# A change to a kernel

A Trainium2 kernel in Tile. Each change is traced through the code before it is run; then its result is given, and at the end why.

## The inputs

From the reference program:

~~~python
D_MODEL = 1024
BATCH = 1
SEQ = 256
DEPTH = 2
N_A = DEPTH // 2
N_B = DEPTH - N_A
MEM_LEN = 256
MEM_HEADS = 4
MEM_DH = D_MODEL // (2 * MEM_HEADS)
MEM_WIDTH = MEM_HEADS * MEM_DH
GLA_HEADS = 4
GLA_DV = D_MODEL // (2 * GLA_HEADS)
GLA_DK = GLA_DV // 2
GLA_QK = GLA_HEADS * GLA_DK
GLA_V = GLA_HEADS * GLA_DV
GLA_RANK = 16
GLA_TAU = 16.0
GLA_CHUNK = 64
NSA_HEADS = 8
NSA_GROUPS = 2
NSA_HPG = NSA_HEADS // NSA_GROUPS
NSA_DH = D_MODEL // (2 * NSA_HEADS)
NSA_WIDTH = NSA_HEADS * NSA_DH
KV_WIDTH = NSA_GROUPS * NSA_DH
CMP_BLOCK = 32
CMP_STRIDE = 16
CMP_HIDDEN = 256
SEL_BLOCK = 64
SEL_TOPN = 16
WINDOW = 512
Q_BLOCK = 128
FFN_DIM = ((8 * D_MODEL // 3 + 127) // 128) * 128
CONV_WIDTH = 3
EPS = 1e-6
A_PROJ = 2 * GLA_QK + 2 * GLA_V + GLA_RANK + MEM_WIDTH
B_PROJ = NSA_WIDTH + 3 * NSA_HEADS + MEM_WIDTH
SHARED_KV_PROJ = 6 * KV_WIDTH
F32 = jnp.float32
DEPTH_2 = 1
CHUNK = 64
N_META = 16
D_MIX = D_MODEL
D_ATTN = D_MIX // 2
HEAD_DIM = 64
D_POOL = D_MIX - D_ATTN
def setup_inputs(seed=0):
    out = dict(first_inputs(seed))
    for name, value in second_inputs(seed + 1).items():
        if name != "x":
            out[name + "_2"] = value
    return out
def setup_inputs(seed=0):
    import zlib
    import numpy as np
    out = dict(_drawn_inputs(seed))
    spreads = {}
    factors = {'g_mem': 8.0,
     'conv_b': 7.468,
     'a_b_alpha': 8.0,
     'a_g_head': 5.127,
     'g_kv': 8.0,
     'pe_k': 8.0,
     'pe_v': 2.681,
     'q_norm_w_2': 6.156,
     'k_norm_w_2': 8.0}
    for name, (base, spread) in spreads.items():
        noise = np.random.default_rng([zlib.crc32(name.encode()), seed]).standard_normal(out[name].shape)
        drawn = base * np.exp(spread * noise) if base else spread * noise
        out[name] = __import__('jax').numpy.asarray(drawn.astype(out[name].dtype))
    for name, factor in factors.items():
        out[name] = (out[name] * factor).astype(out[name].dtype)
    return out
~~~

## The kernel

This version passes the check below. Parts that the changes do not touch are left out, as marked.

~~~python
import numpy as np
import concourse.bass as bass
import concourse.tile as tile
from concourse import mybir
FT = mybir.dt.float32
FR = mybir.dt.float32r
I32 = mybir.dt.int32
U8 = mybir.dt.uint8
AF = mybir.ActivationFunctionType
OP = mybir.AluOpType
AX = mybir.AxisListType
PSUM = bass.MemoryType.PSUM
D, T, KD, META, LT, FF, NF = 1024, 256, 8, 16, 272, 2816, 22
# ... lines 14 to 23 stand in the diff
    return _blk(name, l, [(c0, 128)])
def _half(name, l, c0):
    return [_blk(name, l, [(c0, 512)])]
def _down(name, l, m):
# ... lines 28 to 35 left out
def _consts():
    c = {}
    i = np.arange(128)
    c["ident"] = np.eye(128, dtype=np.float32)
    c["ones"] = np.ones((128, 128), np.float32)
    c["blk"] = (i[:, None] // 64 == i[None, :] // 64).astype(np.float32)
    c["msuf"] = (i[:, None] > i[None, :]).astype(np.float32)
    lv, mk = [], []
    for s in (64, 32, 16, 8, 4, 2, 1):
        j, t = i[:, None], i[None, :]
        same = j // (2 * s) == t // (2 * s)
# ... lines 47 to 53 stand in the diff
    c["gmask"] = np.concatenate(mk, 1)
    t, s = i[:, None] + 128, np.arange(256)[None, :]
    c["dist"] = np.where(t >= s, t - s, 3.0e38).astype(np.float32)
    bc = []
    for tt in range(2):
        t = i[:, None, None, None] + 128 * tt
        j, g, n = np.arange(4)[None, :, None, None], np.arange(2)[None, None, :, None], np.arange(16)[None, None, None, :]
        d = t - (16 * n + 31)
        slope = 2.0 ** -(4.0 * g + j + 1.0)
        bc.append(np.where((d >= 0) & (n < 15), -slope * d, NEG).astype(np.float32).reshape(128, 128))
    c["distc"] = np.concatenate(bc, 1)
    c["hmask"] = (i[:, None] // 16 == np.arange(8)[None, :]).astype(np.float32)
    r = np.zeros((128, 128), np.float32)
# ... lines 67 to 70 left out
    c["four"] = (i[:, None] % 32 == np.arange(32)[None, :]).astype(np.float32)
    r = np.zeros((128, 128), np.float32)
    r[:16] = np.tile(np.eye(16, dtype=np.float32), (1, 8))
# ... lines 74 to 76 left out
GCONST = {k: CONST.pop(k) for k in ("msuf", "mlev", "mpre", "gmask")}
GMASK = GCONST.pop("gmask")
COFF, _o = {}, 0
for _k, _v in CONST.items():
    COFF[_k] = (_o, _v.shape[1])
    _o += _v.shape[1]
NCONST = _o
VOFF, _o = {}, 0
for _k, _n in (("g_mix0", 8), ("g_mix1", 8), ("g_ffn0", 8), ("g_ffn1", 8), ("g_mem0", 8), ("g_mem1", 8), ("g_kv", 8),
               ("g_final", 8), ("norm1", 8), ("norm2", 8), ("conv_w0", 66), ("conv_w1", 66), ("conv_b0", 22),
               ("conv_b1", 22), ("g_head", 1), ("qn", 1), ("kn", 1), ("pool_scale", 4), ("b_fg", 1), ("pe_k", 16),
               ("pe_v", 16)):
    VOFF[_k] = (_o, _n)
    _o += _n
NVEC = _o
class Ev:
    def __init__(self):
        self.t = None
class Slots:
    def __init__(self, tiles):
        self.free = [(0.0, i, t) for i, t in enumerate(tiles)]
        self.n = len(tiles)
class Op:
    def __init__(self, eng, dur, fn, lat=0.0, table=None):
        self.eng, self.dur, self.fn, self.lat, self.table = eng, dur, fn, lat, table
class Thread:
    def __init__(self, gen, prio, t, n):
        self.gen, self.prio, self.t, self.n, self.item, self.eng, self.done = gen, prio, t, n, None, None, Ev()
LNEXP, EXPTANH, SILU = "natural_log_exp_and_others", "exp_and_others", "silu_and_others"
TABLES = {"Exp": (LNEXP, EXPTANH), "Ln": (LNEXP,), "Silu": (SILU,), "Tanh": (EXPTANH,)}
LOAD, TICK = 1.3, 3.4
HOP = {"P": 0.2, "V": 0.13, "S": 0.17, "G": 0.17, "D": 0.1}
class Sched:
    def __init__(self, nc):
        self.nc, self.exp_set = nc, LNEXP
        self.at = dict.fromkeys("PVSGD", 0.0)
        self.threads, self.now, self.hop, self.n, self.table, self.busy = [], 0.0, 0.0, 0, None, {}
    def spawn(self, gen, prio=5):
        th = Thread(gen, prio, self.now + self.hop, self.n)
        self.n += 1
        self.threads.append(th)
        self.threads.sort(key=lambda x: (x.prio, x.n))
        self._advance(th, None)
        return th.done
    def set(self, ev):
        ev.t = self.now + self.hop
    def give(self, slots, tile):
        slots.free.append((self.now + self.hop, self.n, tile))
        self.n += 1
    def _advance(self, th, value):
        keep = self.now, self.hop
# ... lines 128 to 135 stand in the diff
            self.threads.remove(th)
        self.now, self.hop = keep
    def _settle(self):
        moved = True
        while moved:
            moved = False
            for th in list(self.threads):
                it = th.item
                if it is None or isinstance(it, Op):
                    continue
                if isinstance(it, Slots):
                    if it.free:
                        best = min(it.free, key=lambda f: f[:2])
                        it.free.remove(best)
                        if best[0] > th.t:
                            th.t, th.eng = best[0], None
# ... lines 152 to 154 left out
                evs = [it] if isinstance(it, Ev) else it
                if all(e.t is not None for e in evs):
                    last = max([e.t for e in evs], default=0.0)
                    if last > th.t:
                        th.t, th.eng = last, None
                    self._advance(th, None)
                    moved = True
    def tables(self, name):
# ... lines 163 to 176 stand in the diff
        while True:
            self._settle()
            best = None
            for th in self.threads:
                it = th.item
                if not isinstance(it, Op):
                    continue
                hop = 0.0 if th.eng is None or it.eng == th.eng in "PD" else HOP[th.eng]
                start = max(self.at[it.eng], th.t + hop)
                cost = start + (LOAD if it.table and self.table not in TABLES[it.table] else 0.0)
                if best is None or cost < best[0] - 1e-9:
                    best = (cost, start, th)
            if best is None:
                assert not self.threads, [(t.prio, t.gen.__name__, type(t.item)) for t in self.threads]
                return max(self.at.values())
            cost, start, th = best
# ... lines 193 to 201 stand in the diff
def _n(ap):
    n = 1
    for s in ap.shape[1:]:
        n *= s
    return n
class Eng:
    def __init__(self, name, eng):
        self.name, self.eng = name, eng
    def __getattr__(self, op):
        f = getattr(self.eng, op)
        def make(out, *a, **k):
            n = _n(out)
            table = None
            if self.name == "S":
                if op == "activation":
                    func = str(a[1]).split(".")[-1]
# ... lines 218 to 221 left out
            elif self.name == "V":
                if op == "tensor_reduce":
                    n = _n(a[0])
# ... lines 225 to 232 left out
            return Op(self.name, d, lambda: f(out, *a, **k), table=table)
# ... lines 234 to 236 left out
        self.ev, self.uses, self.hi, self.lo = Ev(), 0, None, None
# ... lines 238 to 256 left out
def _chunks(plan):
    out, n, size = [], 0, 0
    for i, b in enumerate(plan):
        m = sum(c for _, c in b[2])
        for k in range(b[3], b[4]):
            if n + m > size or n // PIECE != (n + m - 1) // PIECE:
                size, n = (256, PIECE, CHUNK)[min(len(out), 2)], 0
                out.append([0, []])
            out[-1][1].append((i, k, n, m))
# ... lines 266 to 278 left out
class Weights:
    def __init__(self, sch, plan, dram, dma, V, S, raw, hi, lo):
        self.sch, self.plan, self.dram, self.dma, self.V, self.S = sch, plan, dram, dma, V, S
        self.raw, self.hi, self.lo = raw, hi, lo
        self.chunks, tiles = [], [[] for _ in plan]
        for n, ts in _chunks(plan):
            parts = [Piece() for _ in range(0, n, PIECE)]
            for i, _, o, m in ts:
                parts[o // PIECE].uses += 1
                tiles[i].append((parts[o // PIECE], o % PIECE, m))
            self.chunks.append((n, parts, Ev()))
        self.blocks = list(zip(plan, tiles))[::-1]
# ... lines 291 to 301 left out
    def _load(self, dst, src, landed):
        yield self.dma(dst, src)
        self.sch.set(landed)
    def _cuts(self):
        for c in range(len(self.chunks)):
            yield self.chunks[c][2]
            n, parts, _, raw = self.chunks[c]
# ... lines 309 to 314 left out
    def _rest(self, p, raw, o, m, left):
        p.lo = yield self.lo
        yield self.V.tensor_sub(p.lo[:, :m], raw[:, o:o + m], p.hi[:, :m].bitcast(FT))
# ... lines 318 to 321 left out
    def get(self, b):
        have, tiles = self.blocks.pop()
        assert have == b, (have, b)
        return tiles
# ... lines 326 to 330 left out
class Set:
    def __init__(self, pair, n=KD, w=T):
        self.pair, self.hi, self.lo = pair, pair[0][:, :, :w], pair[1][:, :, :w]
        self.ev = [Ev() for _ in range(n)]
def body(tc, io):
# ... lines 336 to 338 left out
    V, S, G = Eng("V", nc.vector), Eng("S", nc.scalar), Eng("G", nc.gpsimd)
    P = nc.tensor
    spawn, give = sch.spawn, sch.give
# ... lines 342 to 344 left out
    def slots(pl, n, shape, name, dt=FT):
        return Slots([pl.tile(shape, dt, name=f"{name}{i}") for i in range(n)])
    def dma(dst, src, q=None):
        n = _n(dst) * 4.0 * dst.shape[0]
        return Op("D", 0.05 + n / 370e3, lambda: (q or nc.sync).dma_start(dst, src), lat=2.0)
    def mmcost(lhsT, rhs):
# ... lines 351 to 376 stand in the diff
    sets = Slots([(base.tile([128, KD, LT], FR, name=f"xh{i}"), base.tile([128, KD, LT], FR, name=f"xl{i}"))
                  for i in range(2)])
    heads = (base.tile([128, KD, T], FR, name="ch"), base.tile([128, KD, T], FR, name="cl"))
    x = base.tile([128, KD, T], FT, name="x")
    mem = base.tile([128, KD, T], FT, name="mem")
    meta = base.tile([128, KD, META], FT, name="meta")
    vec = base.tile([128, NVEC], FT, name="vec")
    cst = base.tile([128, NCONST], FT, name="cst")
    sqs = slots(base, 3, [128, LT], "sqt")
    sums = slots(base, 3, [128, T], "sum")
    norms = Slots([(base.tile([128, 2], FT, name=f"nt{i}"), base.tile([128, T], FT, name=f"nb{i}")) for i in range(3)])
    tiny = slots(base, 12, [128, 32], "tiny")
    diag = slots(base, 1, [128, 2, 128], "dg")
    rb2 = base.tile([128, LT], FT, name="rb2")
    gfn = base.tile([128, KD], FT, name="gfn")
# ... lines 392 to 394 left out
    def v3(t, a, n=None):
        n = n or 512 // a
        return t[:, :a * n].rearrange("p (a b) -> p a b", a=a)
    def C(name):
        o, n = COFF[name]
        return cst[:, o:o + n]
    def vcol(name, i=0):
        o, n = VOFF[name]
        return vec[:, o + i:o + i + 1]
    def vcols(name):
# ... lines 405 to 414 stand in the diff
            for i, (p, o, m) in enumerate(W.get(b)):
                kk = b[3] + i
                yield p.ev, st.ev[kk]
                wh, wl = p.hi[:, o:o + m], p.lo[:, o:o + m]
# ... lines 419 to 422 left out
    def mm3_tok(pss, blocks, st):
        n, k = sum(b[4] - b[3] for b in blocks), 0
        for b in blocks:
            for i, (p, o, m) in enumerate(W.get(b)):
# ... lines 427 to 443 left out
    def proj(b, st, nm, out, ev, scale=None, n=T, rb=None):
        bank = yield acc
        ps = bank[:sum(c for _, c in b[2]), :n]
        yield from mm3(ps, [b], st)
        p = out.shape[0]
        def th():
            yield nm.ev
            r = (nm.rb if rb is None else rb)[:p, :]
            if scale is None:
# ... lines 453 to 458 left out
    def proj_tok(blocks, st, nm, outs, ev):
        bk = []
        for _ in range(2):
            b = yield acc
            bk.append(b)
        n = outs[0].shape[1]
        yield from mm3_tok([b[:, :n] for b in bk], blocks, st)
        def th():
            yield nm.ev
            for tt in range(2):
                yield S.activation(outs[tt], bk[tt][:, :n], AF.Copy, scale=nm.rt[:, tt:tt + 1])
                give(acc, bk[tt])
            sch.set(ev)
        spawn(th(), 2)
    def split(src, hi, lo):
        yield S.copy(hi, src)
        yield V.tensor_sub(lo, src, hi.bitcast(FT))
    def scaled_split(src, g, hi, lo):
        yield S.activation(hi, src, AF.Copy, scale=g)
        yield V.scalar_tensor_tensor(lo, src, g, hi.bitcast(FT), op0=OP.mult, op1=OP.subtract)
    def set_tile(src, g, st, m, after=(), cuts=((0, T, 0),)):
# ... lines 480 to 485 left out
    def rsqrt(v, y, at):
        yield V.tensor_scalar(y.bitcast(I32), v.bitcast(I32), 1, None, op0=OP.logical_shift_right)
        yield V.tensor_scalar(y.bitcast(I32), y.bitcast(I32), -1.0, 1597463007.0, op0=OP.mult, op1=OP.add)
        for _ in range(3):
            yield V.scalar_tensor_tensor(at, y, -0.5, v, op0=OP.mult, op1=OP.mult)
            yield V.tensor_mul(at, at, y)
            yield V.scalar_tensor_tensor(y, at, 1.5, y, op0=OP.add, op1=OP.mult)
# ... lines 493 to 495 left out
        def add(self, src, m, after=(), **kw):
# ... lines 497 to 515 left out
        for tt in range(2):
# ... lines 517 to 520 left out
        for tt in range(2):
# ... lines 522 to 540 left out
    def residual(m, bank, sm, outs, after=()):
# ... lines 542 to 603 left out
    def ffn(l, fs, nm, ready, after, second=False):
        with tc.tile_pool(name=f"ffn{l}", bufs=1, reuse_waits="tile") as pl:
            hid = Set((pl.tile([128, NF, T], FR, name="hh"), pl.tile([128, NF, T], FR, name="hl")), NF)
            fa, fsl, fb = slots(pl, 3, [128, T], "fa"), slots(pl, 3, [128, T], "fs"), slots(pl, 3, [128, T], "fb")
            if not second:
                padded = Slots([])
                def pads():
                    for i in range(3):
                        t = pl.tile([128, T + 2], FT, name=f"pad{i}")
                        yield G.memset(t[:, 0:2], 0.0)
                        give(padded, t)
                spawn(pads(), 1)
            def gate(i, bank, out):
                yield nm.ev
                s = yield fsl
                if second:
# ... lines 620 to 633 left out
                out.append(s)
# ... lines 635 to 645 left out
            for i in range(NF):
                names = ("w_gate_2", "w_up_2") if second else ("w_up", "w_up")
                bank, g = (yield acc), []
                yield from mm3(bank[:, :T], [_std(names[0], 0 if second else l, 128 * i)], fs)
                done = spawn(gate(i, bank, g), 2)
                bank = yield acc
                yield from mm3(bank[:, :T], [_std(names[1], 0 if second else l, (0 if second else FF) + 128 * i)], fs)
# ... lines 653 to 655 left out
            for m in range(8):
                bank = yield acc
                yield from mm3(bank[:, :T], [_down("w_down_2" if second else "w_down", 0 if second else l, m)], hid)
                if m == 7:
                    give(norms, nm.pair)
                after(m, bank)
    x_ev, mem_ev, meta_ev, early_ev, const_ev = [Ev() for _ in range(4)], Ev(), Ev(), Ev(), Ev()
    def load(ev, dst, src, prio=1):
        def th():
# ... lines 665 to 680 stand in the diff
        sq = yield sums
        sm = Sum(sq)
        for j in range(KD):
            set_tile(x[:, j, :], vcol("g_mix0", j), xs, j, after=(x_ev[j // 2], vec_ev))
            sm.add(x[:, j, :], j, after=(x_ev[j // 2],))
        norm_rows(nm, sm, sq)
        nm_mem = Norm((yield norms))
        heads_a = Set(heads)
        sch.exp_set = "natural_log_exp_and_others"
# ... lines 690 to 696 stand in the diff
            def consts():
                yield dma(wal, io["w_alpha"])
                sch.set(wal_ev)
                for a in (0, 576):
                    t = yield e_
                    yield dma(t[:, 0:576], io["gcst"][:, a:a + 576])
                    yield S.copy(gr[:, a:a + 576], t[:, 0:576])
# ... lines 704 to 711 stand in the diff
            def late_loads():
                yield gr_ev
                yield dma(mem, io["mem"])
                sch.set(mem_ev)
                yield dma(meta, io["meta"])
# ... lines 717 to 723 left out
            alrT, qT, kT = t_([64, T], "alrT"), t_([128, 2, T], "gq"), t_([128, 2, T], "gk")
            a_ev, q_ev, k_ev = Ev(), [Ev(), Ev()], [Ev(), Ev()]
            yield from proj(ALR, xs, nm, alrT[0:32, :], a_ev)
            lt, la, lh, ll = t_([128, 2, 256], "lt"), t_([128, 2, 256], "la"), t_([128, 2, 256], "lh", FR), t_([128, 2, 256], "ll", FR)
            la_ev = Ev()
            def decay():
# ... lines 730 to 732 left out
                pz = v3(bank, 2)
# ... lines 734 to 743 left out
                yield from proj(_std("a_w_in", 0, 128 * f), xs, nm, qT[:, f, :], q_ev[f], 0.125)
            for f in range(2):
                yield from proj(_std("a_w_in", 0, 256 + 128 * f), xs, nm, kT[:, f, :], k_ev[f])
            at, ax = t_([128, 2, 2, 2, 128], "gat"), t_([128, 2, 2, 128], "gax")
# ... lines 748 to 755 stand in the diff
                et = yield e_
                e = et.rearrange("p (a b) -> p a b", a=8)
                qe = yield qes
                for half in range(2):
                    bank = yield att
                    a0 = 128 * tt + 512 * half
                    yield pe(*[(bank, w[:, tt, f * 128:f * 128 + 128], gr[:, a0:a0 + 512], i == 0, i == 1)
# ... lines 763 to 767 left out
                yield V.tensor_mul(qe, e[:, l0:l0 + 7], qT[:, f, None, c].to_broadcast([128, 7, 128]))
                ke = e[:, l0:l0 + 7]
                yield V.tensor_mul(ke, ke, kT[:, f, None, c].to_broadcast([128, 7, 128]))
                if tt == 0:
                    yield V.tensor_mul(kx[:, f, :], e[:, 0], kT[:, f, c])
                else:
                    yield V.tensor_mul(qx[:, f, :], e[:, 7], qT[:, f, c])
                kx_ev[tt, f] = Ev()
# ... lines 776 to 789 stand in the diff
                    sch.set(done)
            def levels():
                yield V.memset(at, 0.0)
                for tt in range(2):
# ... lines 794 to 798 left out
                    for lv in range(8):
                        bk = [(yield att), (yield att)]
                        calls = []
                        for f in range(2):
                            et, qe, ke = got[f][0]
                            for e in range(2):
                                r = slice(e * 64, e * 64 + 64)
                                o = bk[e][:, f * 128:f * 128 + 128]
                                if lv < 7:
                                    calls.append((o, ke[r, lv, :], qe[r, lv, :], True, True))
                                else:
                                    calls.append((o, kT[r, f, c], qT[r, f, c], True, True))
                        yield pe(*calls)
                        spawn(copy_level(tt, lv, bk, left, at_ev[tt]), 3)
# ... lines 813 to 815 left out
                bk = [(yield att), (yield att)]
                yield pe(*[(bk[e][:, f * 128:f * 128 + 128], kx[e * 64:e * 64 + 64, f, :], qx[e * 64:e * 64 + 64, f, :], True, True)
                           for f in range(2) for e in range(2)])
                for e in range(2):
                    yield V.tensor_copy(ax[:, e], v3(bk[e], 2, 128))
                    give(att, bk[e])
                sch.set(ax_ev)
            levels_done = spawn(levels(), 3)
            v, v_ev = t_([128, 2, 512], "gv"), Ev()
            yield from proj_tok(_half("a_w_in", 0, 512), xs, nm, [v[:, 0, :], v[:, 1, :]], v_ev)
            sr, r_ev = t_([128, 4, T], "sr"), [Ev() for _ in range(4)]
            for h in range(4):
                yield from proj(_std("a_w_in", 0, 1024 + 128 * h), xs, nm, sr[:, h, :], r_ev[h])
            def out_rows(tt):
# ... lines 830 to 834 left out
                po = v3(bank, 4)
                calls = []
                for h in range(4):
                    calls.append((po[:, h, :], at[:, tt, h % 2, h // 2, :], v[:, tt, h * 128:h * 128 + 128], True, tt == 0))
                    if tt == 1:
                        calls.append((po[:, h, :], ax[:, h % 2, h // 2, :], v[:, 0, h * 128:h * 128 + 128], False, True))
                yield pe(*calls)
# ... lines 842 to 846 left out
                yield V.tensor_mul(on, po, ro[:, :, None].to_broadcast([128, 4, 128]))
# ... lines 848 to 850 left out
                pt = v3(bank, 4)
# ... lines 852 to 870 left out
            mq, mq_ev = t_([128, 4, T], "mq"), [Ev() for _ in range(4)]
# ... lines 872 to 879 left out
            mk_ev, mv_ev = [Ev() for _ in range(4)], Ev()
# ... lines 881 to 889 left out
            yield [nm.ev]
        give(norms, nm.pair)
        fs, sq, nm = Set((yield sets)), (yield sums), Norm((yield norms))
        sm = Sum(sq)
# ... lines 894 to 902 stand in the diff
            b["sm"] = Sum(b["sq"])
        def after0(m, bank):
            residual(m, bank, ((b["sm"], {}),), ((b["ks"], vcol("g_kv", m), WHOLE), (b["qs"], vcol("g_mix1", m), WHOLE)))
# ... lines 906 to 914 stand in the diff
            def t_(shape, name, dt=FT):
                return pl.tile(shape, dt, name=name)
            ck2, ck2_ev = {n: t_([128, 2, 64], f"c{n}2") for n in "kv"}, Ev()
            cks = slots(pl, 2, [128, 4, 256], "ck1")
            def smalls():
                for n in "kv":
                    yield dma(ck2[n], io[f"w_c{n}2"])
# ... lines 922 to 924 left out
            sv4, mkT = t_([128, 4, T], "sv4"), t_([128, 4, T], "mkT")
            mv = sv4.rearrange("p a b -> p (a b)").rearrange("p (a b) -> p a b", a=2)
            for i, n in enumerate("kv"):
# ... lines 928 to 930 left out
                def swap(s0=s0, s1=s1, e0=e0, n=n):
                    yield e0
                    yield dma(s1[0:64, :], s0[64:128, :])
                    yield dma(s1[64:128, :], s0[0:64, :])
                    sch.set(src_ev[n])
                spawn(swap(), 3)
            kbd, vbd, hT = t_([128, 32], "kbd"), t_([128, 8, 64], "vbd"), t_([128, 4, 32], "hT")
            vc, pcT = t_([32, 64], "vc"), t_([128, T], "pcT")
            cmp_ev, pc_ev, gate_ev, gates = Ev(), Ev(), Ev(), t_([128, 2, 24], "gates")
            q, q_ev = t_([128, 4, T], "nq"), [Ev() for _ in range(4)]
# ... lines 941 to 946 left out
            def ck_load(n, a, t):
                yield dma(t, io[f"w_c{n}1"][:, 4 * a:4 * a + 4, :])
                ck_box[n, a].append(t)
                sch.set(ck_box[n, a][0])
            spawn(ck_loads(), 3)
            def compress():
                flat, hq = t_([128, 16, 32], "flat"), t_([128, 2, 256], "hq")
                yield G.memset(flat, 0.0)
                for i, n in enumerate("kv"):
                    yield src_ev[n]
                    o = VOFF[f"pe_{n}"][0]
                    for half in range(2):
                        r = slice(half * 64, half * 64 + 64)
                        for g in range(2):
                            sv = src[n][0 if g == half else 1].rearrange("q (n r b) -> q r b n", r=8, b=2)
                            for jh in range(2):
                                yield V.tensor_add(flat[r, jh * 8:jh * 8 + 8, g * 16:g * 16 + 15], sv[r, :, half, jh:jh + 15],
                                                   vec[r, o + jh * 8:o + jh * 8 + 8, None].to_broadcast([64, 8, 15]))
                    sch.set(flat_ev[i])
                    pq = yield att
                    for a in range(4):
                        yield ck_box[n, a][0]
                        ck1 = ck_box[n, a][1]
                        yield pe(*[(pq[32 * b:32 * b + 32, :256], flat[:, 4 * b + a, :], ck1[:, b, :], a == 0, a == 3) for b in range(4)], side=4)
# ... lines 971 to 976 left out
                yield S.copy(h1, v3(bank, 2)[0:32])
# ... lines 978 to 981 left out
                yield S.activation(h2, h2, AF.Tanh, scale=float(np.sqrt(2.0 / np.pi)))
                yield V.scalar_tensor_tensor(h2, h2, 1.0, h1, op0=OP.add, op1=OP.mult)
                bank = yield att
                pt = v3(bank, 4, 32)
# ... lines 986 to 1054 left out
            def chain(j, g, tt, bias, pT, out):
# ... lines 1056 to 1078 left out
                pt = v3(bank, 2 * nk, 128)
# ... lines 1080 to 1084 left out
            def heads_of(j):
# ... lines 1086 to 1089 left out
                for g in range(2):
                    b = yield biases
                    bs.append(b)
                    yield G.tensor_scalar(b, C("dist"), -2.0 ** -(4 * g + j + 1), None, op0=OP.mult)
                for tt in range(2):
                    for g in range(2):
                        got[g, tt] = yield pTs[tt]
                        evs.append(Ev())
# ... lines 1098 to 1104 left out
                for tt in range(2):
                    nk, c = tt + 1, slice(tt * 128, tt * 128 + 128)
                    calls = [(po[g * 64:g * 64 + 64, c], vbd[:, 2 * j + g, :], pcT[:, c], True, False) for g in range(2)]
                    for b in range(2):
                        for k in range(nk):
                            for g in range(2):
                                calls.append((po[g * 64:g * 64 + 64, c], vsw[:, k, b * 128 + g * 64:b * 128 + g * 64 + 64],
                                              got[g, tt][:, b * nk + k, :], False, b == 1 and k == nk - 1))
                    yield pe(*calls, side=2)
                for (_, tt), t in got.items():
# ... lines 1115 to 1121 left out
            mq, mq_ev = t_([128, 4, T], "mq"), [Ev() for _ in range(4)]
# ... lines 1123 to 1128 left out
            mk_ev, mv_ev = [Ev() for _ in range(4)], Ev()
# ... lines 1130 to 1137 left out
        give(norms, nm.pair)
        give(norms, nm_mem.pair)
        fs, sq, nm = Set((yield sets)), (yield sums), Norm((yield norms))
        sm = Sum(sq)
# ... lines 1142 to 1154 stand in the diff
            t = yield tiny
            for j in range(KD):
                yield S.activation(t[:, :META] if j else msq[:, :META], meta[:, j, :], AF.Square)
                if j:
                    yield V.tensor_add(msq[:, :META], msq[:, :META], t[:, :META])
                yield from scaled_split(meta[:, j, :], vcol("norm1", j), hs.hi[:, j, 128:144], hs.lo[:, j, 128:144])
# ... lines 1161 to 1169 left out
            give(tiny, t)
            sch.set(rm_ev)
        def after1(m, bank):
            residual(m, bank, ((c["s4"], {}), (c["shh"], {"scale": vcol("g_final", m)})),
# ... lines 1174 to 1183 stand in the diff
        def both_norms():
            yield s4.ev[KD - 1]
            a, b = (yield tiny), (yield tiny)
            yield from mean_tok(sq4, a[:, 0:2])
            give(sums, sq4)
            yield from rsqrt(a[:, 0:2], nm4.rt, a[:, 2:4])
            yield shh.ev[KD - 1]
# ... lines 1191 to 1205 left out
        def hidden():
            yield from bcast_tok(nm4.rt, (nm4.rb[:, 0:128], nm4.rb[:, 128:256]))
            yield hs.ev
            for m in range(KD):
                yield V.scalar_tensor_tensor(x[:, m, :], x[:, m, :], vcol("g_final", m), nm4.rb, op0=OP.mult, op1=OP.mult)
# ... lines 1211 to 1219 stand in the diff
            def t_(shape, name, dt=FT):
                return pl.tile(shape, dt, name=name)
            sel, wpool, sel_ev, wp_ev = t_([8, 1024], "sel"), t_([128, 4, 128], "wpool"), Ev(), Ev()
            load(sel_ev, sel, io["sel"], 5)
            load(wp_ev, wpool, io["w_pool"], 5)
            coef, coef_ev = t_([128, 2], "coef"), Ev()
            q, k = t_([128, 4, T], "fq"), t_([128, 4, LT], "fk")
# ... lines 1227 to 1232 left out
            def head_norm(buf, n, cf, ev, out):
# ... lines 1234 to 1249 left out
                for sl, t in zip(hn, (mt, yt, zt)):
                    give(sl, t)
                sch.set(out)
            f1, f2, cum, one8 = t_([8, LT], "f1"), t_([8, LT], "f2"), t_([8, LT], "cum"), t_([8, LT], "one8")
            cumt, f_ev, cum_ev = t_([128, 2, 8], "cumt"), Ev(), Ev()
            def forget():
# ... lines 1256 to 1267 left out
                pt = v3(bank, 2, 8)
# ... lines 1269 to 1273 left out
            biases = Slots([(pl.tile([128, 144], FT, name=f"fbias0_{i}"), pl.tile([128, LT], FT, name=f"fbias1_{i}")) for i in range(3)])
            p_ = slots(pl, 4, [128, LT], "fp")
            pms, pmT, pm_ev = [t_([128, 8, 16], f"pm{tt}") for tt in range(2)], t_([128, T], "pmT"), Ev()
            pT = {(h, tt): t_([128, tt + 1, 128], f"fpT{h}_{tt}") for h in range(8) for tt in range(2)}
            qn_ev, kn_ev = [Ev() for _ in range(4)], [Ev() for _ in range(4)]
            p_ev = {(h, tt): Ev() for h in range(8) for tt in range(2)}
            def head(h):
# ... lines 1281 to 1285 left out
                yield pe((bank[:, :LT], sel[:, h * 128:h * 128 + 128], cum, True, True))
                ends = []
                for tt in range(2):
# ... lines 1289 to 1291 left out
                    ends.append(Ev())
# ... lines 1293 to 1296 left out
            def chain(h, tt, n, b, end):
                j, r, d0 = h // 2, slice((h % 2) * 64, (h % 2) * 64 + 64), 144 * tt
                yield G.affine_select(b[:, d0:d0 + 128], b[:, d0:d0 + 128], pattern=[[-1, 128]], compare_op=OP.is_ge,
# ... lines 1300 to 1349 left out
            def pooling(g, bank):
# ... lines 1351 to 1356 left out
                for i in range(g + 1):
                    d, o = 1 << i, (1 << (i + 1)) - 1
                    s2 = yield ss
                    yield G.tensor_add(s2[:, o:], s[:, o:], s[:, o - d:LT - d])
                    if s is not u:
# ... lines 1362 to 1378 left out
            v, vm, vmb = t_([128, 2, 512], "fv"), t_([16, 512], "fvm"), t_([128, 8, 64], "vmb")
            vts, v_ev, vm_ev = slots(pl, 2, [128, LT], "vt"), [Ev() for _ in range(4)], Ev()
            def values(j, vt, ev):
                yield ev
                bank = yield att
                pv = v3(bank, 3, 128)
# ... lines 1385 to 1390 left out
            def meta_values():
# ... lines 1392 to 1394 left out
                yield V.tensor_mul(vmb, v3(bank, 8), C("hmask")[:, :, None].to_broadcast([128, 8, 64]))
# ... lines 1396 to 1404 left out
            def mix(j):
# ... lines 1406 to 1409 left out
                calls = []
                for tt in range(2):
                    c = slice(tt * 128, tt * 128 + 128)
                    for i in range(tt + 2):
                        for e in range(2):
                            h = 2 * j + e
                            o = po[e * 64:e * 64 + 64, c]
                            if i <= tt:
                                calls.append((o, v[:, i, h * 64:h * 64 + 64], pT[h, tt][:, i, :], i == 0, False))
                            else:
                                calls.append((o, vmb[:, h, :], pmT[:, c], False, True))
                yield pe(*calls, side=2)
# ... lines 1422 to 1427 left out
            def first(m, bank):
                part[m] = residual(m, bank, (), (), (h_ev,))
            yield from out_half("w_out_2", 4, heads_c, first)
            yield heads_c.ev
        fs, sq, nm = Set((yield sets)), (yield sums), Norm((yield norms))
        sm = Sum(sq)
# ... lines 1434 to 1442 stand in the diff
                yield V.tensor_add(y[:, :T], bank[:, :T], x[:, m, :])
                give(acc, bank)
                yield dma(io["out"][m], y[:, :T], )
                give(sqs, y)
            spawn(th(), 1)
        yield from ffn(2, fs, nm, tuple, last, second=True)
    with tc.manual_schedule():
        sch.tables(LNEXP)
        spawn(main(), 9)
# ... lines 1452 to 1458 stand in the diff
def _layout(inputs, plan):
    a = {k: np.asarray(v) for k, v in inputs.items()}
    def src(b):
        w = a[b[0]]
        return w if b[1] is None else w[b[1]]
    bo = a["b_w_out"]
    a["b_w_out"] = np.concatenate([bo[:, 0:512].reshape(-1, 2, 4, 64, D).transpose(0, 2, 1, 3, 4).reshape(-1, 512, D),
                                   bo[:, 512:]], 1)
    w = np.zeros(NW, np.float32)
    o = 0
    for n, tiles in _chunks(plan):
        view = w[o:o + 128 * n].reshape(128, n)
        for i, k, p, _ in tiles:
# ... lines 1472 to 1480 left out
    vec = np.zeros((128, NVEC), np.float32)
    def put(name, v):
        o, n = VOFF[name]
        vec[:v.shape[0], o:o + n] = v
# ... lines 1485 to 1491 left out
    put("g_final", cols(a["g_final"]))
    put("norm1", cols(a["norm1_w_2"][0]))
    put("norm2", cols(a["norm2_w_2"][0]))
    put("g_head", cols(a["a_g_head"][0]))
    put("qn", np.concatenate([a["q_norm_w_2"][0]] * 2)[:, None])
    put("kn", np.concatenate([a["k_norm_w_2"][0]] * 2)[:, None])
# ... lines 1498 to 1501 left out
    wal = np.zeros((64, 256), np.float32)
    wal[0:16] = a["a_w_alpha"][0]
    wal[32] = a["a_b_alpha"][0]
    sel = np.zeros((8, 8, 128), np.float32)
    for h in range(8):
        sel[h, h] = -1.0
    def feat(v):
        return np.ascontiguousarray(v.T.reshape(KD, 128, -1).transpose(1, 0, 2))
    def ktiles(v):
        return np.ascontiguousarray(v.reshape(-1, 128, v.shape[1]).transpose(1, 0, 2))
    def quarters(v):
        return np.ascontiguousarray(v.reshape(4, 4, 128, 256).transpose(2, 1, 0, 3).reshape(128, 16, 256))
    return {
        "w": w, "x": feat(a["x"][0]), "mem": feat(a["mem"][0]), "meta": feat(a["meta_tokens_2"]), "vec": vec,
        "cst": np.concatenate(list(CONST.values()), 1), "gcst": np.concatenate(list(GCONST.values()), 1), "gmask": GMASK,
        "sel": sel.reshape(8, 1024), "w_alpha": wal,
        "w_ck1": quarters(a["w_ck1"]), "w_cv1": quarters(a["w_cv1"]), "w_ck2": ktiles(a["w_ck2"]),
# ... lines 1519 to 1532 stand in the diff
    from concourse.bass_utils import run_bass_kernel_spmd
    nc, plan = build()
    arrays = _layout(inputs, plan)
    r = run_bass_kernel_spmd(nc, [{f"in_{n}_dram": v for n, v in arrays.items()}], core_ids=[0])
    out = r.results[0]["out_0_dram"]
    return np.ascontiguousarray(out.reshape(D, T).T).reshape(1, T, D)
~~~

## The check

Each version is built for the chip and then run in the instruction-level simulator with its race detector on. The run must end, and the outputs must be finite and agree with the reference within bounds. A version can fail by a data race, a semaphore race, a deadlock, NaN or inf, wrong values, a read of memory that it has not written, or a refusal by the build. The simulator fills memory that was never written with NaN and refuses most reads of bytes that still belong to an earlier tile. Tile gives a tile its slot at its first write; tiles of one tag take their slots in the order in which the code first writes them, while other ready work may be reordered; a deadlock over slots is found when the kernel is built.

## Change 1, to the kernel above

~~~diff
--- before.py
+++ after.py
@@ -14,10 +14,7 @@
 EPS = 1e-6
 NEG = -3.0e38
 CHUNK, PIECE, NW = 2048, 1024, 37322752
-DEBUG = False
 NP = 4
-TC = {}
-LOG = None
 def _blk(name, l, cols, k0=0, k1=8):
     return (name, l, tuple(cols), k0, k1)
 def _std(name, l, c0):
@@ -47,7 +44,7 @@
         second = (t % (2 * s)) >= s
         mid = (t // (2 * s)) * 2 * s + s
         lv.append((same & np.where(second, (j >= mid) & (j <= t), (j > t) & (j < mid))).astype(np.float32))
-        mk.append((same & (j < mid)).astype(np.float32)[:, np.flatnonzero(second[0])])
+        mk.append((same & second & (j < mid)).astype(np.float32))
     mk.append(np.eye(128, dtype=np.float32))
     c["mlev"] = np.concatenate(lv, 1)
     c["mpre"] = (i[:, None] <= i[None, :]).astype(np.float32)
@@ -128,8 +125,6 @@
         self.now, self.hop = th.t, HOP.get(th.eng, 0.0)
         try:
             th.item = th.gen.send(value)
-            if LOG is not None and isinstance(th.item, Slots): th.why = "slot " + str(th.item.free[0][2] if th.item.free else th.item.n)[:40]
-            elif LOG is not None and not isinstance(th.item, Op): th.why = "ev"
         except StopIteration:
             th.item = None
             th.done.t = th.t
@@ -163,14 +158,14 @@
         self.table = name
         self.nc.scalar.preload_act_table_set(name)
         self.at["S"] += LOAD
-    def array(self, start, dur, share):
+    def array(self, start, dur):
         tick = int(start / TICK)
         if self.busy.get(tick - 1, 0.0) < 0.37 * TICK:
             dur *= 2
         left = dur
         while left > 0:
             n = min(left, (tick + 1) * TICK - start)
-            self.busy[tick] = self.busy.get(tick, 0.0) + n * share
+            self.busy[tick] = self.busy.get(tick, 0.0) + n
             left, start, tick = left - n, start + n, tick + 1
         return dur
     def run(self):
@@ -193,9 +188,8 @@
             it = th.item
             if it.table and self.table not in TABLES[it.table]:
                 self.tables(self.exp_set if it.table == "Exp" else TABLES[it.table][0])
-            if LOG is not None: old = self.at[it.eng]; r = it.fn(); LOG.append((it.eng, old, cost, it.dur, th.gen.__name__, getattr(th, "why", ""), th.gen.gi_frame.f_lineno, th.gen.gi_yieldfrom.gi_frame.f_lineno if th.gen.gi_yieldfrom is not None else 0, th.prio, getattr(it, 'n', 1), getattr(getattr(r, 'ins', r), 'name', None), id(th)))
-            else: it.fn()
-            dur = it.dur if it.eng != "P" else self.array(cost, it.dur, it.share)
+            it.fn()
+            dur = it.dur if it.eng != "P" else self.array(cost, it.dur)
             self.at[it.eng] = cost + dur
             th.t, th.eng = cost + dur + it.lat, it.eng
             self._advance(th, None)
@@ -351,26 +345,19 @@
         n = _n(rhs)
         if lhsT.dtype == FR:
             return 0.000425 * n if n >= 256 else 0.213
-        return 0.0017 * n if n >= 128 else 0.02 + 0.0008 * _n(lhsT) + 0.0008 * n
+        return 0.0017 * n if n >= 128 else 0.05 + 0.001 * n
     def pe(*calls, side=1):
         def fn():
             for o, a, b, s, e in calls:
                 r = P.matmul(o, a, b, start=s, stop=e)
             return r
-        cost = [mmcost(a, b) for _, a, b, _, _ in calls]
-        op = Op("P", sum(cost) / side, fn)
-        op.share = sum(c * a.shape[0] * _n(a) for c, (_, a, _, _, _) in zip(cost, calls)) / 16384.0 / op.dur
-        op.n = len(calls)
-        return op
+        return Op("P", sum(mmcost(a, b) for _, a, b, _, _ in calls) / side, fn)
     def tr(*calls):
         def fn():
             for o, a, b in calls:
                 r = P.transpose(o, a, b)
             return r
-        op = Op("P", 0.11 * len(calls), fn)
-        op.share = calls[0][1].shape[0] * _n(calls[0][1]) / 16384.0
-        op.n = len(calls)
-        return op
+        return Op("P", 0.11 * len(calls), fn)
     base = pool("base")
     W = Weights(sch, _plan(), io["w"], dma, V, S, slots(base, 2, [128, CHUNK], "wraw"),
                 slots(base, NP, [128, PIECE], "whi", FR), slots(base, NP, [128, PIECE], "wlo", FR))
@@ -405,10 +392,6 @@
         o, n = VOFF[name]
         return vec[:, o:o + n]
     ident, ones = C("ident"), C("ones")
-    def dbg(name, ap):
-        if DEBUG:
-            d = nc.dram_tensor("dbg_" + name, tuple(ap.shape), FT, kind="ExternalOutput").ap()
-            nc.gpsimd.dma_start(d, ap)
     def mm3(ps, blocks, st, cols=lambda a: a):
         n, k = sum(b[4] - b[3] for b in blocks), 0
         for b in blocks:
@@ -665,16 +648,12 @@
             yield dma(dst, src)
             sch.set(ev)
         spawn(th(), prio)
-    vec_ev = Ev()
-    def gains():
-        yield vec_ev
-        yield V.tensor_mul(gfn, vcols("g_final"), vcols("norm1"))
     def main():
+        vec_ev = Ev()
         load(vec_ev, vec, io["vec"])
         W.start()
         for i in range(4):
             load(x_ev[i], x[:, 2 * i:2 * i + 2, :], io["x"][:, 2 * i:2 * i + 2, :], 1 if i < 2 else 2)
-        spawn(gains(), 7)
         load(early_ev, cst[:, :256], io["cst"][:, :256], 3)
         load(const_ev, cst[:, 256:], io["cst"][:, 256:], 7)
         xs, nm = Set((yield sets)), Norm((yield norms))
@@ -690,7 +669,7 @@
         with tc.tile_pool(name="gla", bufs=1, reuse_waits="tile") as pl:
             def t_(shape, name, dt=FT):
                 return pl.tile(shape, dt, name=name)
-            gc, gr = t_([128, 576], "gc", U8), t_([128, 1152], "gr", FR)
+            gc, gr = t_([128, 1024], "gc", U8), t_([128, 1152], "gr", FR)
             wal = t_([64, 256], "wal")
             e_ = slots(pl, 2, [128, 1024], "ge")
             gc_ev, gr_ev, wal_ev = Ev(), Ev(), Ev()
@@ -704,8 +683,8 @@
                     give(e_, t)
                 sch.set(gr_ev)
                 t = yield e_
-                yield dma(t[:, 0:576], io["gmask"])
-                yield G.tensor_copy(gc, t[:, 0:576])
+                yield dma(t, io["gmask"])
+                yield G.tensor_copy(gc, t)
                 give(e_, t)
                 sch.set(gc_ev)
             spawn(consts(), 3)
@@ -748,8 +727,6 @@
             kx, qx = t_([128, 2, 128], "gkx"), t_([128, 2, 128], "gqx")
             qes = slots(pl, 2, [128, 7, 128], "gqe")
             at_ev, ax_ev, kx_ev = [Ev(), Ev()], Ev(), {}
-            def later(a, lv):
-                return a.rearrange("p f (n w) -> p f n w", n=1 << lv)[:, :, :, 64 >> lv:]
             def expo(tt, f, out):
                 c = slice(tt * 128, tt * 128 + 128)
                 yield la_ev, gr_ev
@@ -776,14 +753,9 @@
                 sch.set(kx_ev[tt, f])
                 out.append((et, qe, ke))
             def copy_level(tt, lv, bk, left, done):
+                m = gc[:, None, 128 * lv:128 * lv + 128].to_broadcast([128, 2, 128])
                 for e in range(2):
-                    if lv < 7:
-                        m = gc[:, None, 64 * lv:64 * lv + 64].to_broadcast([128, 2, 64])
-                        m = m.rearrange("p f (n w) -> p f n w", n=1 << lv)
-                        o, i = later(at[:, tt, e], lv), later(v3(bk[e], 2, 128), lv)
-                    else:
-                        o, i, m = at[:, tt, e], v3(bk[e], 2, 128), gc[:, None, 448:576].to_broadcast([128, 2, 128])
-                    yield V.copy_predicated(o, m, i)
+                    yield V.copy_predicated(at[:, tt, e], m, v3(bk[e], 2, 128))
                     give(att, bk[e])
                 left[0] -= 1
                 if not left[0]:
@@ -894,9 +866,6 @@
         yield from out_half("a_w_out", 4, heads_a, lambda m, bank: residual(
             m, bank, ((sm, {}),), ((fs, vcol("g_ffn0", m), WHOLE),), (part[m],)))
         norm_rows(nm, sm, sq)
-        if DEBUG:
-            yield sm.ev
-            dbg("x_mix0", x)
         b = {}
         def ready0():
             b["ks"], b["qs"], b["nm"], b["sq"] = Set((yield sets)), Set((yield sets)), Norm((yield norms)), (yield sums)
@@ -906,9 +875,6 @@
         yield from ffn(0, fs, nm, ready0, after0)
         ks, qs, nm = b["ks"], b["qs"], b["nm"]
         norm_rows(nm, b["sm"], b["sq"])
-        if DEBUG:
-            yield b["sm"].ev
-            dbg("x_ffn0", x)
         sch.exp_set = "exp_and_others"
         heads_b = Set(heads)
         with tc.tile_pool(name="nsa", bufs=1, reuse_waits="tile") as pl:
@@ -1142,13 +1108,11 @@
         yield from out_half("b_w_out", 4, heads_b, lambda m, bank: residual(
             m, bank, ((sm, {}),), ((fs, vcol("g_ffn1", m), WHOLE),), (part[m],)))
         norm_rows(nm, sm, sq)
-        if DEBUG:
-            yield sm.ev
-            dbg("x_mix1", x)
         rm_ev, c = Ev(), {}
         def ready1():
             c["hs"], c["sq4"], c["sqh"] = Set((yield sets), w=LT), (yield sums), (yield sums)
             c["s4"], c["shh"] = Sum(c["sq4"]), Sum(c["sqh"])
+            yield V.tensor_mul(gfn, vcols("g_final"), vcols("norm1"))
             spawn(meta_rows(c["hs"]), 4)
         def meta_rows(hs):
             msq = yield tiny
@@ -1174,10 +1138,6 @@
                      ((c["hs"], gfn[:, m:m + 1], ((0, 128, 0), (128, 128, 144))),))
         yield from ffn(1, fs, nm, ready1, after1)
         hs, sq4, sqh, s4, shh = c["hs"], c["sq4"], c["sqh"], c["s4"], c["shh"]
-        if DEBUG:
-            yield s4.ev
-            yield shh.ev
-            dbg("x_ffn1", x)
         nm2, nm4 = Norm(), Norm((yield norms))
         nm2.rb = rb2
         h_ev = Ev()
@@ -1211,9 +1171,6 @@
             give(norms, nm4.pair)
             sch.set(h_ev)
         spawn(both_norms(), 1)
-        if DEBUG:
-            yield h_ev
-            dbg("h", x)
         sch.exp_set = "natural_log_exp_and_others"
         heads_c = Set(heads)
         with tc.tile_pool(name="fox", bufs=1, reuse_waits="tile") as pl:
@@ -1434,9 +1391,6 @@
         yield from out_half("w_out_2", 0, heads_c, lambda m, bank: residual(
             m, bank, ((sm, {}),), ((fs, vcol("norm2", m), WHOLE),), (part[m],)))
         norm_rows(nm, sm, sq)
-        if DEBUG:
-            yield sm.ev
-            dbg("h_mix", x)
         def last(m, bank):
             def th():
                 y = yield sqs
@@ -1452,7 +1406,6 @@
         end = sch.run()
     assert not W.blocks
     ctx.close()
-    print("scheduled", end)
     return W.plan, end
 def strided(a):
     return bass.AP(tensor=a.tensor, offset=a.offset, ap=[list(a.ap[0]), [144, 2], [1, 128]])
@@ -1519,14 +1472,14 @@
         "w_cv2": ktiles(a["w_cv2"]), "w_pool": np.ascontiguousarray(a["w_pool_2"][0].transpose(1, 0, 2)),
     }
 SHAPES = {"w": (NW,), "x": (128, KD, T), "mem": (128, KD, T), "meta": (128, KD, META), "vec": (128, NVEC),
-          "cst": (128, NCONST), "gcst": (128, 1152), "gmask": (128, 576), "sel": (8, 1024), "w_alpha": (64, 256), "w_ck1": (128, 16, 256),
+          "cst": (128, NCONST), "gcst": (128, 1152), "gmask": (128, 1024), "sel": (8, 1024), "w_alpha": (64, 256), "w_ck1": (128, 16, 256),
           "w_cv1": (128, 16, 256), "w_ck2": (128, 2, 64), "w_cv2": (128, 2, 64), "w_pool": (128, 4, 128)}
 def build():
     import concourse.bacc as bacc
     nc = bacc.Bacc("TRN2", target_bir_lowering=False, num_devices=1)
     io = {n: nc.dram_tensor(f"in_{n}_dram", s, FT, kind="ExternalInput").ap() for n, s in SHAPES.items()}
     io["out"] = nc.dram_tensor("out_0_dram", (KD, 128, T), FT, kind="ExternalOutput").ap()
-    with tile.TileContext(nc, **TC) as tc:
+    with tile.TileContext(nc) as tc:
         plan, _ = body(tc, io)
     return nc, plan
 def kernel(**inputs):
~~~

### Trace

1. Hunks in order.
 - Globals `DEBUG`, `TC`, `LOG` go.
 - `mk.append` now gives full 128-column masks, one per level.
 - `_advance` and `run` lose the `LOG` lines.
 - `array` loses `share`, and its busy sum loses the factor.
 - `mmcost` has another small-N formula; `pe` and `tr` return a plain `Op`.
 - `dbg` and its `if DEBUG` blocks go.
 - `gains` goes, `vec_ev` moves into `main`, and the `gfn` product moves into `ready1`.
 - `gc` grows to [128, 1024] U8, and the `gmask` load and cast take the whole `ge` slot.
 - `later` goes, and `copy_level` uses full-width masks.
 - `SHAPES["gmask"]` becomes (128, 1024). The print and `**TC` go.

2. Mask width. `mk` receives seven arrays from the loop over s = 64..1 and then `np.eye(128)`. `same` is [128,128], `second` is [1,128] because `t = i[None, :]`, and `j < mid` is [128,128]. Each product is therefore [128,128]. The concatenation is 8 × 128 = 1024 columns. `SHAPES["gmask"]` is (128, 1024), `GMASK` is that array, `t` is a `ge` slot of [128, 1024], and `gc` is [128, 1024]. The four agree. `gcst` does not move: 128 + 896 + 128 = 1152.

3. Mask content, level by level. Level 0 has s = 64, so `second` is t ≥ 64 and mid = 64; the mask is j < 64 with t ≥ 64. The old form kept only columns 64..127 of `same & (j < mid)` and wrote them through `later` to `64 >> 0` = 64 onward, the same set. A middle level, lv = 3, s = 8: within each 16-column group, columns 8..15 with j in the first eight rows of that group. Old `later` used n = 8 groups of 16 and took `64 >> 3` = 8 onward: again equal. Last, lv = 6, s = 1: odd t with j = t − 1; old form took n = 64 groups of width 2, column 1 onward. Level 7 is the diagonal at 896:1024, read by `128 * 7`. So the selected elements are the same at every level, and the levels are disjoint.

4. Operand shapes of the new copy. `m` is `gc[:, None, 128 * lv:128 * lv + 128].to_broadcast([128, 2, 128])`. The output `at[:, tt, e]` of `[128, 2, 2, 2, 128]` is [128, 2, 128]. The input `v3(bk[e], 2, 128)` takes 256 columns as [128, 2, 128]. All three match. One tensor input is in PSUM (`bk[e]`); the mask is in SBUF, so the Trainium skill's limit of one PSUM tensor input for VectorE holds. Both SBUF operands start at partition 0, so no quadrant mismatch arises.

5. Does the wider read touch unwritten PSUM? `levels` builds calls for f = 0, 1 with `o = bk[e][:, f * 128:f * 128 + 128]`, with start and stop True and 128-wide operands `ke[r, lv, :]` and `qe[r, lv, :]`. Both halves of 0..255 are written on all 128 partitions before `spawn(copy_level(...))`. Each bank gets two groups, both opening with start. The second clears only status bits, and the Trainium skill says `first_mm` clears bits and not data, so columns 0..127 survive, since nothing accumulates there later. Elements outside the mask are not stored. No unwritten byte is read.

6. The writer of `gc`. `yield dma(t, io["gmask"])` fills all 1024 columns of the slot, then `G.tensor_copy(gc, t)` casts fp32 0/1 to U8, all 1024. Both operands are in SBUF, which GpSimd may touch. The slot is given back only after the cast, and `gc_ev` is set after that. The wait on `gc_ev` in `levels` would be among lines 794 to 798, which are left out, but they are not changed. Tile derives the read-after-write dependency from the tile accesses provided the cast is emitted first, as before.

7. Space. `gc` grows by 448 bytes per partition, while the gla pool otherwise keeps its tiles. The total cannot be formed from the printed lines; the growth is small.

8. The `gfn` product. Can its reader come first? The reader is `gfn[:, m:m + 1]` in `after1`, called in the `for m in range(8)` loop of `ffn(1, ...)`. `ready1` writes `c["hs"]` and `c["s4"]`, which `after1` also needs, so `ready` must be consumed before those calls; the call itself is in left-out lines 653 to 655. `ready1` was already a generator through `(yield sets)`, so an additional yield of an `Op` does not alter its kind. `sch.run` executes the product before the generator moves on to `spawn(meta_rows(...))` and returns. `meta_rows` uses `vcol("norm1", j)`, not `gfn`. Thus the product is emitted before the first `gfn` read, on Vector, and Tile puts the wait on ScalarE's scale operand.

9. Sources of that product. `vcols("g_final")` and `vcols("norm1")` are slices of `vec`, whose DMA is emitted by `load(vec_ev, vec, io["vec"])` at the start of `main`. Layer 0 already waited for it through `after=(x_ev[j // 2], vec_ev)` in `set_tile`. The load is long emitted when `ready1` runs. `gfn` gets its first write late, while the ffn1 pool is open; it has its own tag in `base`, so its place does not depend on another tile's release.

10. `vec_ev` inside `main`. Printed uses are the load and the `set_tile` call, both in `main`, and nested functions there can see it. Helpers outside `main` would lose the name; none printed uses it apart from the removed `gains`. Left-out lines cannot be checked.

11. Scheduler arithmetic. `array(self, start, dur)` has one printed call, `self.array(cost, it.dur)`, which matches. `op.share` and `op.n` have no printed reader left: `it.share` and the `LOG` line are gone. `mmcost` for n < 128 is positive. These numbers decide emission order, which free tile a thread gets from a `Slots`, and where tables are loaded; values and semaphores follow from dependencies. Could a new order strand slots? `levels` takes two `att` banks in succession and then emits matmuls; `copy_level` returns each without taking another slot. Release there never waits on a further bank. Other holders of `att` are partly left out, so a hold-and-wait cycle under another order is a residual doubt only, with no printed line that builds one.

12. Removed `DEBUG`, `LOG`, `TC`: all printed uses go in the same diff. `dbg` issued nothing with `DEBUG` False. `tile.TileContext(nc)` equals the call with an empty dict. The removed waits on `sm.ev` and `h_ev` stood under `if DEBUG`, so nothing emitted depended on them.

13. Weighing. No printed place leads to a failure. The riskiest new access is the full-width `copy_predicated` read of 256 PSUM columns, closed by the two `o = bk[e][:, f * 128:f * 128 + 128]` writes; next is the late `gfn` write, closed by its place in `ready1` ahead of `after1`. What remains is the altered emission order and unseen uses of removed names. The forecast is that the version will pass.

Verdict before the run: it passes the check (chance of passing: 91 in 100).

### Result

The version passed the check.

## Why change 1 passed

A near version read memory that it had not written, or went out of bounds:

~~~text
RuntimeError: Attempt to read data for sbuf tensor tiny4_95 (id: 43) accessed memory that's uninitialized
~~~

From that version to this one (the hunks that bear on the fault; 13 others are left out):

~~~diff
--- before.py
+++ after.py
@@ -189,6 +189,6 @@
             if it.table and self.table not in TABLES[it.table]:
                 self.tables(self.exp_set if it.table == "Exp" else TABLES[it.table][0])
-            else: it.fn()
-            dur = it.dur if it.eng != "P" else self.array(cost, it.dur, it.share)
+            it.fn()
+            dur = it.dur if it.eng != "P" else self.array(cost, it.dur)
             self.at[it.eng] = cost + dur
             th.t, th.eng = cost + dur + it.lat, it.eng
~~~

The easiest break was in `run`, not in the masks. The passing kernel has `if LOG is not None: ...` followed by `else: it.fn()`. If only the `LOG` line is deleted, that `else` attaches to the `if` above it, `if it.table and self.table not in TABLES[it.table]:`. This is ordinary Python syntax, read from the code. An op that needs a table switch would then call `self.tables(...)` and never emit its own instruction, while its thread still advances and later readers are emitted. This version replaces the `else` with an unconditional `it.fn()`, so every chosen op is emitted after any table load.

The near version's hunk prints exactly the dangling `else: it.fn()`. Its message, uninitialized data in `tiny4_95`, fits a dropped ScalarE activation that should have written a `tiny` slot, likely directly; the message does not name the writer. Each switch drops one op, since `tables` sets `self.table`.

The rest holds too. The eight masks of 128 columns make 1024, the same in `gc`, `gmask` and the DMA, and the wide `copy_predicated` reads two halves that the matmuls both wrote. The `gfn` product sits in `ready1`, whose `c["hs"]` `after1` also needs.

On a chip. No chip run of this version is shown, and a pass in the simulator leaves that open.

The trace in hindsight. The forecast was right, but the trace missed the place that broke the near version. Step 1 says only that "`_advance` and `run` lose the `LOG` lines", and step 12 counts removed names; neither asks which `if` the `else: it.fn()` would belong to, or notes that `it.fn()` now stands alone. No step is stated falsely. The numbers recount: 8 × 128 = 1024 columns, 1024 − 576 = 448 bytes, 128 + 896 + 128 = 1152. Step 8 rests on left-out lines for the call of `ready`, steps 6 and 10 for the `gc_ev` wait and other uses of `vec_ev`, step 11 for other holders of `att`. The pass settles, for this build, the doubts over a slot deadlock, the lost name and space.

To carry over. When a debug `if ... else` is deleted from a dispatch loop, check which `if` the remaining `else` pairs with, and that the real call still runs on every path, including the one that loads an activation table.
